# A change to a kernel

A Trainium2 kernel in raw Bass for eight cores. Each change is traced through the code before it is run; then its result is given, and at the end why.

## The inputs

From the reference program:

~~~python
D_MODEL = 1024
BATCH = 4
SEQ = 4096
DEPTH = 1
PLE_DIM = 256
HEAD_DIM = 64
DILATED_CFG = ((128, 1), (512, 4), (2048, 16))
N_GROUPS = 3
HEADS_PER_GROUP = 8
ATT_HEADS = N_GROUPS * HEADS_PER_GROUP
ATT_QKV = ATT_HEADS * HEAD_DIM
ATT_OUT = HEADS_PER_GROUP * HEAD_DIM
ROT_DIM = HEAD_DIM // 4
ROPE_THETA = 500000.0
GLA_HEADS = 4
GLA_DK = 128
GLA_DV = 256
GLA_KEY = GLA_HEADS * GLA_DK
GLA_VAL = GLA_HEADS * GLA_DV
GLA_GATE_RANK = 16
GLA_TAU = 16.0
GLA_CHUNK = 64
EPS = 1e-6
IN_SPLITS = (ATT_QKV, ATT_QKV, ATT_QKV, ATT_OUT,
             GLA_KEY, GLA_KEY, GLA_VAL, GLA_GATE_RANK, GLA_VAL,
             D_MODEL, D_MODEL)
IN_COLS = sum(IN_SPLITS)
def setup_inputs(seed: int = 0) -> dict:
    key = jax.random.key(seed)
    ks = jax.random.split(key, 18)
    f32 = jnp.float32
    def nrm(k, shape, fan_in):
        return jax.random.normal(k, shape, f32) * (fan_in ** -0.5)
    def gain(k, shape):
        return 1.0 + 0.1 * jax.random.normal(k, shape, f32)
    return {
        "x": jax.random.normal(ks[0], (BATCH, SEQ, D_MODEL), f32),
        "p": jax.random.normal(ks[1], (DEPTH, BATCH, SEQ, PLE_DIM), f32),
        "positions": jnp.broadcast_to(jnp.arange(SEQ, dtype=jnp.int32), (BATCH, SEQ)),
        "norm_g": gain(ks[2], (DEPTH, D_MODEL)),
        "w_in": nrm(ks[3], (DEPTH, D_MODEL, IN_COLS), D_MODEL),
        "qk_norm_q": gain(ks[4], (DEPTH, HEAD_DIM)),
        "qk_norm_k": gain(ks[5], (DEPTH, HEAD_DIM)),
        "gla_gate_w2": nrm(ks[6], (DEPTH, GLA_GATE_RANK, GLA_KEY), GLA_GATE_RANK),
        "gla_gate_b": 0.1 * jax.random.normal(ks[7], (DEPTH, GLA_KEY), f32),
        "gla_norm_g": gain(ks[8], (DEPTH, GLA_DV)),
        "w_att_proj": nrm(ks[9], (DEPTH, ATT_OUT, D_MODEL), ATT_OUT),
        "w_gla_proj": nrm(ks[10], (DEPTH, GLA_VAL, D_MODEL), GLA_VAL),
        "w_out": nrm(ks[11], (DEPTH, D_MODEL, D_MODEL), D_MODEL),
        "ple_norm_g": gain(ks[12], (DEPTH, D_MODEL)),
        "w_ple_gate": nrm(ks[13], (DEPTH, D_MODEL, D_MODEL), D_MODEL),
        "w_ple": nrm(ks[14], (DEPTH, PLE_DIM, D_MODEL), PLE_DIM),
    }
~~~

## The kernel

This version passes the check below. Parts that the changes do not touch are left out, as marked.

~~~python
import numpy as np
import ml_dtypes
import concourse.bass as bass
import concourse.mybir as mybir
from concourse.bass_utils import run_bass_kernel_spmd
F32 = mybir.dt.float32
BF16 = mybir.dt.bfloat16
I32 = mybir.dt.int32
AF = mybir.ActivationFunctionType
ALU = mybir.AluOpType
AX = mybir.AxisListType
NPBF = ml_dtypes.bfloat16
D = 1024
T = 2048
NT = T // 128
EPS = 1e-6
C_QA, C_KA, C_VA, C_ZA, C_QG, C_KG, C_VG, C_GLR, C_ZG, C_GA, C_GB = (
# ... lines 18 to 41 left out
        self.J = B - 16 // d
# ... lines 43 to 78 left out
def group_columns(g):
    if g < 2:
        gi = GROUPS[g + 1][1]
# ... lines 82 to 95 stand in the diff
        self.count = 0
        self.dram(nc)
        self.sbuf()
        self.banks = [nc.alloc_psum_tensor("bank%d" % i, [128, 512], F32).ap() for i in range(8)]
        self.bankb = [b.bitcast(BF16) for b in self.banks]
    def dram(self, nc):
        def din(name, shape, dt):
            return nc.dram_tensor(name, list(shape), dt, kind="ExternalInput").ap()
        self.xs = din("xs", [4096, D], F32)
        self.posb = din("posb", [128, NB], I32)
        self.invf = din("invf", [128, 8], F32)
        self.pT_d = din("pT", [256, T], F32)
        self.cbf_d = din("cbf", [128, 13 * 128], BF16)
        self.trif_d = din("trif", [128, 128], F32)
        self.ng_d = din("ng", [128, D], F32)
        self.png_d = din("png", [128, D], F32)
        self.gq_d = din("gqb", [128, 64], F32)
# ... lines 113 to 119 stand in the diff
        self.w_out = din("w_out", [D, D], F32)
        self.w_pg = din("w_pg", [D, D], F32)
        self.w_ple = din("w_ple", [256, D], F32)
        self.out_d = nc.dram_tensor("out", [T, D], F32, kind="ExternalOutput").ap()
        self.scru = nc.dram_tensor("scru", [T, D], BF16, kind="Internal").ap()
        self.scr = {4: nc.dram_tensor("scr4", [T, 520], BF16, kind="Internal").ap(),
                    16: nc.dram_tensor("scr16", [T, 520], BF16, kind="Internal").ap()}
    def alloc(self, name, shape, dt):
        nbytes = int(np.prod(shape[1:])) * (4 if dt in (F32, I32) else 2)
        off = (self.top + 63) // 64 * 64
        self.top = off + nbytes
        assert self.top <= 229344, ("SBUF overflow", self.top)
        self.count += 1
        return self.nc.alloc_sbuf_tensor_at("%s_%d" % (name, self.count), list(shape), dt, offset=off).ap()
    def ring(self, name, n, shape, dt):
        return [self.alloc(name, shape, dt) for _ in range(n)]
    def sbuf(self):
# ... lines 137 to 142 left out
        dead = self.top
        self.trif = self.alloc("trif", [128, 128], F32)
# ... lines 145 to 151 stand in the diff
        self.top = dead
        self.pTb = [self.alloc("pTb", [128, T], BF16)]
        assert self.top <= end
        self.top = end
        self.hTo = self.alloc("hTo", [128, 8, T], BF16)
        self.hTh = self.alloc("hTh", [128, 8, T], BF16)
# ... lines 158 to 187 left out
    def sbuf_gla(self, tables, base):
        first = self.wbuf[0].rearrange("p c n -> p (c n)")
        second = self.wbuf[1].rearrange("p c n -> p (c n)")
        self.Wkg = second[:, 0:4096].rearrange("p (c n) -> p c n", c=8)
        self.Wqg = second[:, 4096:8192].rearrange("p (c n) -> p c n", c=8)
        self.ktT = [second[:, 8192 + k * 512:8192 + (k + 1) * 512] for k in range(8)]
        self.Wvg = self.uaT.rearrange("p c t -> p (c t)").rearrange("p (c n) -> p c n", c=8)
# ... lines 195 to 208 stand in the diff
        self.xn = [qt[:, 2 * k:2 * k + 2].rearrange("p a i t -> p (a i t)") for k in (2, 3)]
        late = self.alloc("late", [128, 2, 1024], BF16)
        self.U = self.alloc("U", [128, 4, 256], F32)
        vg = self.alloc("vg", [128, 2, 1024], BF16)
# ... lines 213 to 219 stand in the diff
        self.ss3 = self.alloc("ss", [128, 4], F32)
        self.Sb = [late[:, k] for k in range(2)]
        self.vg = [vg[:, k] for k in range(2)]
        self.ubb = [ubb[:, k] for k in range(2)]
# ... lines 224 to 226 left out
        self.ktk = [self.ktk4[k // 4][:, k % 4] for k in range(8)]
# ... lines 228 to 237 left out
        self.kf = self.alloc("kf", [128, NB, 8], F32)
        self.sinT = self.alloc("sinT", [128, NB, 8], F32)
# ... lines 240 to 248 stand in the diff
    def sbuf_merge(self, base, limit):
# ... lines 250 to 254 left out
        self.sg = self.ring("sg", 2, [128, 512], F32)
# ... lines 256 to 261 left out
        self.yT = self.alloc("yT", [128, 8, T], BF16)
# ... lines 263 to 268 left out
    def sbuf_final(self, base, limit):
# ... lines 270 to 283 left out
        self.junk5 = self.alloc("junk", [128, D], BF16)
# ... lines 285 to 287 left out
    def hsrc(self, L0, n, step, c):
        src, s = (self.hTh, L0) if L0 < T else (self.hTo, L0 - T)
        return src[:, c, s:s + (n - 1) * step + 1:step]
SIGNALS = (
    "cbf_in", "ngb_in", "w2_in", "const_b", "pos_in", "x_in0", "x_in1", "x_in2", "x_in3", "wgl_in", "wk_in", "wq_in", "wv_in", "w1_in", "w2_in0", "w2_in1", "w2_in2",
    "x_sq", "x_ln", "x_rs", "xn", "x_tr", "hT",
    "posf", "ang", "angstep", "angle", "table",
# ... lines 295 to 301 stand in the diff
    "m_in0", "m_in1", "m_in2", "big_in", "png_in", "y_ps", "sg", "y1", "y2", "yT",
# ... lines 303 to 309 left out
def sp_gla(nc, m, s):
# ... lines 311 to 326 stand in the diff
        sp.dma_start(out=dst, in_=src).then_inc(s["const_b"], 16)
    for t in range(8, 32):
        x_load(t)
    sp.wait_ge(s["k_ps"], 32)
    sp.wait_ge(s["q_ps"], 16)
    sp.dma_start(out=m.posi, in_=m.posb).then_inc(s["pos_in"], 16)
    sp.dma_start(out=m.invt, in_=m.invf).then_inc(s["pos_in"], 16)
def sp_attention(nc, m, s):
    sp = nc.sync
# ... lines 336 to 362 left out
    sp = nc.sync
    sp.wait_ge(s["z_ps"], 48)
    sp.dma_start(out=m.pngb, in_=m.png_d).then_inc(s["png_in"], 16)
    for J in range(NT):
        if J >= 3:
            sp.wait_ge(s["x1"], 2 * (J - 2))
        sp.dma_start(out=m.xt5[J % 3], in_=m.xs[T + J * 128:T + (J + 1) * 128, :]).then_inc(s["xr_in%d" % (J % 3)], 16)
# ... lines 370 to 377 left out
def attn_project(nc, m, s, b, tile, col, done):
    pe = nc.tensor
    W = m.wbuf[b.gidx % 2][:, :, col:col + 512]
# ... lines 381 to 384 left out
        mm = pe.matmul(m.banks[tile % 3], lhsT=m.hsrc(b.L0, 128, b.d, c), rhs=W[:, c, :], start=(c == 0), stop=(c == 7))
    mm.then_inc(s[done], 1)
def pe_attention(nc, m, s):
# ... lines 388 to 437 left out
        J = b.J
# ... lines 439 to 449 left out
        bank = m.banks[6 + st]
# ... lines 451 to 471 left out
    for i, a, b, c, e in iterations():
# ... lines 473 to 504 left out
        if NB <= i < NB + 3:
            if i == NB:
                pe.wait_ge(s["w2_in2"], 96)
# ... lines 508 to 511 left out
def unit_tokens(m, u):
    src, b = (m.hTh, 3 - u // 4) if u < 16 else (m.hTo, (u - 16) // 4)
    return [src[:, c, b * 512:(b + 1) * 512] for c in range(8)]
def unit_tile(u):
    return (u // 4) % 2 * 4 + u % 4
def pe_gla(nc, m, s):
    pe = nc.tensor
# ... lines 519 to 525 stand in the diff
        pv = m.bankb[x_bank(t)].rearrange("p (c t) -> p c t", t=128)
        for c in range(8):
            x = pe.transpose(out=pv[:, c, :], in_=m.xn_of(t)[:, c * 128:(c + 1) * 128], identity=m.ident)
        x.then_inc(s["x_tr"], 1)
    def gate_rows(g, bank):
        if g >= 6:
            pe.wait_ge(s["ktT"], 4 * g)
# ... lines 533 to 548 stand in the diff
        bank = m.banks[(1, 3)[u % 2] if u < 16 else 1]
        if u >= 17:
            pe.wait_ge(s["ktT"], u)
# ... lines 552 to 558 stand in the diff
        for c in range(8):
            mm = pe.matmul(bank, lhsT=m.Wkg[:, c, h * 128:(h + 1) * 128], rhs=hs[c], start=(c == 0), stop=(c == 7))
        mm.then_inc(s["k_ps"], 1)
    def q_proj(u):
        h = u % 4
        bank = m.banks[3 if u < 20 else 0]
        if 17 <= u < 20:
            pe.wait_ge(s["qtT"], u - 16)
        if u == 16:
            pe.wait_ge(s["ktT"], 16)
            pe.wait_ge(s["wq_in"], 32)
        if u >= 20:
            pe.wait_ge(s["ef"], u + 1)
        hs = unit_tokens(m, u)
        for c in range(8):
            mm = pe.matmul(bank, lhsT=m.Wqg[:, c, h * 128:(h + 1) * 128], rhs=hs[c], start=(c == 0), stop=(c == 7))
        mm.then_inc(s["q_ps"], 1)
    def k_transposes(u):
        bank = (2, 5)[u % 2] if u < 16 else 2
        tv = m.bankb[bank][:, 0:512].rearrange("p (i t) -> p i t", t=128)
        pe.wait_ge(s["ktT"], u + 1)
        if u >= 17:
            pe.wait_ge(s["ktk"], u)
# ... lines 582 to 590 stand in the diff
        t.then_inc(s["kt_ps"], 1)
# ... lines 592 to 598 stand in the diff
            it, i = 3 - k // 4, k % 4
            mm = pe.matmul(m.banks[6 + c % 2], lhsT=m.xg[k][:, c * 128:(c + 1) * 128], rhs=m.kd[it][i],
                           start=(k == 0), stop=(k == 15))
        mm.then_inc(s["gt_ps"], 1)
    def halo_state(c):
# ... lines 604 to 609 stand in the diff
                           skip_group_check=True)
        mm.then_inc(s["s_ps"], 1)
    def values(j):
        for half in range(2):
# ... lines 614 to 618 left out
            for c in range(8):
                mm = pe.matmul(m.banks[3 + half], lhsT=m.hTo[:, c, j * 128:(j + 1) * 128],
                               rhs=m.Wvg[:, c, half * 512:(half + 1) * 512], start=(c == 0), stop=(c == 7))
            mm.then_inc(s["v_ps"], 1)
    def inner(j):
# ... lines 624 to 630 left out
        for h in range(4):
            u = 16 + 4 * n + h
            mm = pe.matmul(m.banks[5][:, h * 128:(h + 1) * 128], lhsT=m.ktT[unit_tile(u)][:, i * 128:(i + 1) * 128],
                           rhs=m.qtT[unit_tile(u)][:, i, :], start=True, stop=True)
        mm.then_inc(s["att_ps"], 1)
    def state_sum(j):
        n, i = j // 4, j % 4
        pe.wait_ge(s["ktk"], 16 + 4 * n + 4)
        for hp in range(2):
            pe.wait_ge(s["vg"], 2 * j + hp + 1)
            for hh in range(2):
                h = 2 * hp + hh
                mm = pe.matmul(m.banks[3 + hp][:, hh * 256:(hh + 1) * 256], lhsT=m.ktk[4 * (n % 2) + i][:, h, :],
                               rhs=m.vg[j % 2][:, h * 256:(h + 1) * 256], start=True, stop=True)
            mm.then_inc(s["kv_ps"], 1)
    def outputs(j):
# ... lines 647 to 649 left out
        for hp in range(2):
            if j == 0:
                pe.wait_ge(s["gt"], 8)
            else:
                pe.wait_ge(s["ubb"], 4 * (j - 1) + 2 * hp + 2)
            for hh in range(2):
# ... lines 656 to 662 left out
                mm = pe.matmul(reg, lhsT=m.am[j % 2][:, h, :], rhs=m.vg[j % 2][:, h * 256:(h + 1) * 256],
                               start=False, stop=True)
            mm.then_inc(s["o_ps"], 1)
# ... lines 666 to 673 stand in the diff
        elif j >= 1:
            pe.wait_ge(s["ubT"], j)
        uv = m.bankb[4 if j == 14 else 2].rearrange("p (c t) -> p c t", t=128)
        for c in range(8):
            t = pe.transpose(out=uv[:, c, :], in_=m.ubb[j % 2][:, c * 128:(c + 1) * 128], identity=m.ident)
# ... lines 679 to 698 stand in the diff
    for x in range(4):
        u = 16 + x
        if x >= 1:
            logits(u)
# ... lines 703 to 708 stand in the diff
            x_transposes(X_STEPS[17 + x][0])
        if x >= 1:
            k_proj(u)
            halo_state(2 * x - 1)
# ... lines 713 to 719 stand in the diff
    halo_state(7)
    k_transposes(19)
    for j in range(16):
# ... lines 723 to 730 left out
        inner(j)
# ... lines 732 to 743 stand in the diff
            attn_project(nc, m, s, ALLB[0], ALLB[0].kt, 512, "k_mm")
# ... lines 745 to 750 stand in the diff
        outputs(j)
        if j < 12:
            q_proj(u)
# ... lines 754 to 756 left out
def z_product(nc, m, s, k):
    pe = nc.tensor
    tg, which, fc = Z_TILES[k]
    W = m.Wzg if which == "g" else m.Wza
    if k >= 8:
        pe.wait_ge(s["sz"], k - 7)
    for c in range(8):
        mm = pe.matmul(m.banks[k % 8], lhsT=W[:, c, fc * 128:(fc + 1) * 128],
# ... lines 765 to 773 left out
def pe_merge(nc, m, s):
    pe = nc.tensor
    for it in range(32):
# ... lines 777 to 784 left out
        B = [m.banks[(4 * it + k) % 8] for k in range(4)]
        for p, (poff, nk, goff) in enumerate(((0, 4, 4), (12, 8, 20))):
            if it >= 2:
                if p == 0:
                    pe.wait_ge(s["y1"], it - 1)
                else:
                    pe.wait_ge(s["y2"], it - 1)
# ... lines 792 to 797 left out
            if it >= 2:
                pe.wait_ge(s["sg"], 2 * (it - 2) + p + 1)
            for c in range(8):
                mm = pe.matmul(B[2 * p + 1], lhsT=wt[:, goff + c, :], rhs=m.hTo[:, c, tok], start=(c == 0), stop=(c == 7))
# ... lines 802 to 810 stand in the diff
            for c in range(8):
                mm = pe.matmul(m.banks[2 * (J % 2) + half], lhsT=m.yT[:, c, J * 128:(J + 1) * 128],
                               rhs=m.Wo[:, c, half * 512:(half + 1) * 512], start=(c == 0), stop=(c == 7))
            mm.then_inc(s["o_mm"], 1)
# ... lines 815 to 822 left out
    def ple(J):
        for half in range(2):
            if J >= 2:
                pe.wait_ge(s["sg5m"], 2 * (J - 2) + half + 1)
            for c in range(2):
                mm = pe.matmul(m.banks[4 * (J % 2) + half], lhsT=m.pTb[c][:, J * 128:(J + 1) * 128],
                               rhs=m.Wpl[:, c, half * 512:(half + 1) * 512], start=(c == 0), stop=(c == 1))
            mm.then_inc(s["ple_mm"], 1)
    def gate(J):
        pe.wait_ge(s["xnT"], J + 1)
        for half in range(2):
            if J >= 2:
                pe.wait_ge(s["sg5"], 2 * (J - 2) + half + 1)
            for c in range(8):
                mm = pe.matmul(m.banks[4 * (J % 2) + 2 + half], lhsT=m.xnT[J][:, c, :],
                               rhs=m.Wpg[:, c, half * 512:(half + 1) * 512], start=(c == 0), stop=(c == 7))
            mm.then_inc(s["pg_mm"], 1)
    for J in range(NT):
# ... lines 841 to 850 left out
    for J in range(1, NT):
# ... lines 852 to 861 left out
def act_turns(nc, m, s, lo, hi):
# ... lines 863 to 870 left out
    for i, a, b, c, e in iterations():
# ... lines 872 to 905 left out
        if a is not None and not a.halo:
            act.wait_ge(s["q_mm"], a.m + 1)
            act.wait_ge(s["ssq"], a.n + a.m)
            act.activation(out=m.sqs[(a.n + a.m + 1) % 2], in_=m.banks[a.qt % 3], func=AF.Square, scale=0.125).then_inc(
                s["sqq"], 1)
def act_exp(nc, m, s, c, st):
    act = nc.scalar
    act.wait_ge(s["scores"], 2 * c.m + st + 1)
    for which in range(2):
# ... lines 915 to 917 left out
        act.activation(out=m.PT[e % 4], in_=m.banks[4 + which], func=AF.Exp, scale=0.125).then_inc(s["ex"], 1)
def act_gla(nc, m, s):
# ... lines 920 to 931 stand in the diff
        act.activation(out=col, in_=col, func=AF.Exp, scale=-0.5).then_inc(s["x_rs"], 1)
    def sines():
        for k, dst in enumerate((m.sinT, m.cosT)):
            act.wait_ge(s["angle"], k + 1)
            act.activation(out=dst, in_=m.angr[k], func=AF.Sin).then_inc(s["table"], 1)
# ... lines 937 to 943 stand in the diff
        if u >= 2:
            act.wait_ge(s["ek"], u - 1)
# ... lines 946 to 952 stand in the diff
        ef, h = m.ef[u % 2], u % 4
        act.wait_ge(s["cum"], u + 1)
        if u >= 2:
            act.wait_ge(s["ktT"], u - 1)
        if u < 16:
            act.wait_ge(s["nr"], u + 1)
            act.activation(out=m.ek[u % 2], in_=ef, func=AF.Exp, scale=1.0 / 16, bias=m.nr[u // 4 + 1][:, h:h + 1]).then_inc(
                s["ek"], 1)
            return
        act.activation(out=m.ek[u % 2], in_=ef, func=AF.Exp, scale=1.0 / 16).then_inc(s["ek"], 1)
        act.wait_ge(s["ek"], u + 1)
        n = (u - 16) // 4
        act.activation(out=m.dec[:, h, 4 * n:4 * n + 4], in_=ef[:, 127:512:128], func=AF.Exp, scale=-1.0 / 16).then_inc(
            s["dec"], 1)
        act.wait_ge(s["dec"], u - 15)
        act.activation(out=ef, in_=ef, func=AF.Exp, scale=-1.0 / 16).then_inc(s["eq"], 1)
# ... lines 969 to 981 left out
    def states(j):
        for h in range(4):
# ... lines 984 to 987 left out
            act.activation(out=m.Sb[j % 2][:, h * 256:(h + 1) * 256], in_=m.U[:, h, :], func=AF.Copy,
                           scale=m.dec[:, h, j:j + 1]).then_inc(s["Sb"], 1)
    def norms(j):
        for h in range(4):
            act.wait_ge(s["o_ps"], 2 * j + h // 2 + 1)
            if h == 0 and j >= 1:
# ... lines 994 to 1000 stand in the diff
        act.wait_ge(s["oln"], j + 1)
# ... lines 1002 to 1017 stand in the diff
        u = 16 + x
        if x >= 1:
            gate(u)
        decays(u)
# ... lines 1022 to 1025 left out
    for half in range(2):
        act.wait_ge(s["s_ps"], 8)
        act.wait_ge(s["u0"], half + 1)
        act.activation(out=m.Sb[1][:, half * 512:(half + 1) * 512], in_=m.banks[4 + half], func=AF.Copy).then_inc(s["sb0"], 1)
    for j in range(16):
        u = 20 + j
# ... lines 1032 to 1049 stand in the diff
    for k in range(48):
        act.wait_ge(s["z_ps"], k + 1)
# ... lines 1052 to 1058 left out
    for it in range(32):
# ... lines 1060 to 1064 left out
def act_final(nc, m, s):
# ... lines 1066 to 1068 left out
    def stats(J):
        col = m.ss5[:, J:J + 1]
        act.wait_ge(s["x1"], 2 * J + 2)
        if J >= 1:
            act.wait_ge(s["f_sq"], J)
        act.activation(out=m.junk5, in_=m.x1[J], func=AF.Square, accum_out=col).then_inc(s["f_sq"], 1)
        act.wait_ge(s["f_sq"], J + 1)
        act.activation(out=col, in_=col, func=AF.Sqrt, scale=1.0 / D, bias=EPS).then_inc(s["f_root"], 1)
# ... lines 1077 to 1087 left out
    for J in range(NT):
# ... lines 1089 to 1095 left out
    for J in range(1, NT):
# ... lines 1097 to 1143 left out
def dve_turns(nc, m, s, lo, hi):
# ... lines 1145 to 1157 left out
        bank = m.banks[tile % 3].rearrange("p (h e) -> p h e", e=64)
# ... lines 1159 to 1187 left out
        J = c.J
# ... lines 1189 to 1198 left out
    for i, a, b, c, e in iterations():
# ... lines 1200 to 1242 left out
        if i == 2:
            v.wait_ge(s["u_st1"], 128)
        if c is not None and c.d == 1:
# ... lines 1246 to 1259 stand in the diff
        v.tensor_copy(out=m.hT_of(t), in_=m.bankb[x_bank(t)].rearrange("p (c t) -> p c t", t=128)).then_inc(s["hT"], 1)
    def sums(u):
        ef, h = m.ef[u % 2], u % 4
        v.wait_ge(s["sp"], u + 1)
        if u < 16:
            v.tensor_tensor_scan(out=ef, data0=ef, data1=ef, initial=0.0, op0=ALU.add, op1=ALU.max).then_inc(s["cum"], 1)
# ... lines 1266 to 1268 left out
            v.scalar_tensor_tensor(out=m.nr[u // 4 + 1][:, h:h + 1], in0=ef[:, 511:512], scalar=-1.0 / 16,
                                   in1=m.nr[u // 4][:, h:h + 1], op0=ALU.mult, op1=ALU.add).then_inc(s["nr"], 1)
        else:
            v.tensor_tensor_scan(out=ef, data0=m.rmask, data1=ef, initial=0.0, op0=ALU.mult, op1=ALU.add).then_inc(s["cum"], 1)
    def keys(u):
        bank = m.banks[(1, 3)[u % 2] if u < 16 else 1]
        v.wait_ge(s["k_ps"], u + 1)
        v.wait_ge(s["ek"], u + 1)
        if u >= 8:
            v.wait_ge(s["kt_ps"], u - 7)
        if u >= 24:
            v.wait_ge(s["att_ps"], 4 * ((u - 24) // 4) + 4)
        v.tensor_tensor(out=m.ktT[unit_tile(u)], in0=bank, in1=m.ek[u % 2], op=ALU.mult).then_inc(s["ktT"], 1)
    def queries(u):
        bank = m.banks[3 if u < 20 else 0]
        v.wait_ge(s["q_ps"], u - 15)
        v.wait_ge(s["eq"], u - 15)
# ... lines 1286 to 1292 stand in the diff
    def key_rows(u):
        bank = (2, 5)[u % 2] if u < 16 else 2
        h = u % 4
        tv = m.bankb[bank][:, 0:512].rearrange("p (i t) -> p i t", t=128)
        v.wait_ge(s["kt_ps"], u + 1)
        if u < 16:
            dst = m.kd4[u // 4][:, :, h * 128:(h + 1) * 128]
        else:
            dst = m.ktk4[(u // 4) % 2][:, :, h, :]
        if u >= 24:
            v.wait_ge(s["kv_ps"], 2 * (4 * ((u - 24) // 4) + 4))
        v.tensor_copy(out=dst, in_=tv).then_inc(s["ktk"], 1)
# ... lines 1305 to 1310 left out
    def states(j):
        for h in range(4):
# ... lines 1313 to 1318 left out
            else:
# ... lines 1320 to 1322 left out
                v.scalar_tensor_tensor(out=m.U[:, h, :], in0=m.U[:, h, :], scalar=m.dec[:, h, j - 1:j], in1=kv,
                                       op0=ALU.mult, op1=ALU.add).then_inc(s["U"], 1)
    def out_norm(j):
        v.wait_ge(s["ors"], j + 1)
        if j >= 2:
            v.wait_ge(s["ub_ps"], j - 1)
        for h in range(4):
            v.scalar_tensor_tensor(out=m.ubb[j % 2][:, h * 256:(h + 1) * 256],
                                   in0=m.banks[6 + h // 2][:, (h % 2) * 256:(h % 2 + 1) * 256],
                                   scalar=m.ss3[:, h:h + 1], in1=m.gnb, op0=ALU.mult, op1=ALU.mult).then_inc(s["ubb"], 1)
    def out_rows(j):
        v.wait_ge(s["ub_ps"], j + 1)
        if j >= 2:
# ... lines 1336 to 1341 stand in the diff
    rows(0)
    normalise(3)
# ... lines 1344 to 1356 stand in the diff
            rows(t)
        for t in X_STEPS[2 + u]:
            normalise(t)
    for x in range(4):
# ... lines 1361 to 1375 left out
        for t in X_STEPS[18 + x]:
            normalise(t)
    key_rows(19)
# ... lines 1379 to 1381 left out
            s["u0"], 1)
# ... lines 1383 to 1406 stand in the diff
            dve_positions(nc, m, s)
# ... lines 1408 to 1414 left out
def dve_z(nc, m, s):
    v = nc.vector
    v.wait_ge(s["ua"], 16)
    v.wait_ge(s["u_in"], 256)
    for k, (tg, which, fc) in enumerate(Z_TILES):
        v.wait_ge(s["sz"], k + 1)
        if which == "g":
            dst = m.ubtok(fc, tg)
            v.tensor_tensor(out=dst, in0=dst, in1=m.sz[k % 2].rearrange("p (k t) -> p k t", t=128), op=ALU.mult).then_inc(
                s["z_out"], 1)
        else:
            dst = m.uaT[:, fc, tg * 512:(tg + 1) * 512]
            v.tensor_tensor(out=dst, in0=dst, in1=m.sz[k % 2], op=ALU.mult).then_inc(s["z_out"], 1)
def dve_merge(nc, m, s):
# ... lines 1429 to 1431 left out
    for it in range(32):
        fc, tg = it // 4, it % 4
        B = [m.banks[(4 * it + k) % 8] for k in range(4)]
# ... lines 1435 to 1439 left out
        v.tensor_tensor(out=m.sg[1], in0=B[2], in1=m.sg[1], op=ALU.mult).then_inc(s["y2"], 1)
# ... lines 1441 to 1444 left out
def dve_final(nc, m, s):
# ... lines 1446 to 1450 left out
        col = m.ss5[:, J:J + 1]
# ... lines 1452 to 1458 left out
    for J in range(NT):
# ... lines 1460 to 1469 left out
    for J in range(NT):
        for half in range(2):
            hc = slice(half * 512, (half + 1) * 512)
            sg = m.sg5[J % 2][:, hc]
# ... lines 1474 to 1479 left out
            v.tensor_tensor(out=m.o5[J % 2][:, hc], in0=sg, in1=m.x1[J][:, hc], op=ALU.add).then_inc(s["of"], 1)
# ... lines 1481 to 1485 left out
def columns(m, c0, c1, col, width):
    return m.w_in[c0 * 128:c1 * 128, col:col + width].rearrange("(c p) n -> p c n", p=128)
def pool_gla(nc, m, s):
    pool = nc.gpsimd
    pool.dma_start(out=m.Wgl, in_=columns(m, 0, 8, C_GLR, 16)).then_inc(s["wgl_in"], 16)
    pool.wait_ge(s["x_in1"], 16)
    for k in range(4):
        pool.dma_start(out=m.Wkg[:, 2 * k:2 * k + 2, :], in_=columns(m, 2 * k, 2 * k + 2, C_KG, 512)).then_inc(s["wk_in"], 16)
    for k in range(2):
        pool.wait_ge(s["k_ps"], 2 * k + 1)
        pool.dma_start(out=m.Wqg[:, 4 * k:4 * k + 4, :], in_=columns(m, 4 * k, 4 * k + 4, C_QG, 512)).then_inc(s["wq_in"], 16)
    for k in range(4):
        pool.wait_ge(s["k_ps"], 2 * k + 5)
        c, col = 4 * (k % 2), 512 * (k // 2)
        pool.dma_start(out=m.Wvg[:, c:c + 4, col:col + 512], in_=columns(m, c, c + 4, C_VG + col, 512)).then_inc(s["wv_in"], 16)
    pool.wait_ge(s["gt_ps"], 8)
    for j in range(16):
        if j < 6:
            pool.wait_ge(s["v_ps"], 2 * j + 2)
            o, col = ((512, C_KA + 1024), (1024, C_VA + 1024), (0, C_QA + 1024))[j // 2]
            c = 4 * (j % 2)
            pool.dma_start(out=m.wbuf[0][:, c:c + 4, o:o + 512], in_=columns(m, c, c + 4, col, 512)).then_inc(s["w1_in"], 16)
# ... lines 1508 to 1512 left out
def pool_attention(nc, m, s):
# ... lines 1514 to 1516 left out
    for g in range(3):
# ... lines 1518 to 1521 left out
        for p in range(6):
            pool.wait_ge(s["k_mm"], first.n + 2 * p + 1)
            o, col = group_columns(g)[p // 2]
# ... lines 1525 to 1539 left out
        for (nch, off), src in zip(FC_PART, srcs):
# ... lines 1541 to 1559 left out
    for J in range(NT):
# ... lines 1561 to 1585 left out
def _other_gain(g):
    return np.tile(np.concatenate([np.ones(16, np.float32), g[16:]]), 2).astype(np.float32)
_CACHE = {}
def _prep_inputs(x, p, positions, norm_g, w_in, qk_norm_q, qk_norm_k, gla_gate_w2, gla_gate_b,
                 gla_norm_g, w_att_proj, w_gla_proj, w_out, ple_norm_g, w_ple_gate, w_ple):
    blocks, NB = _blocks()
# ... lines 1592 to 1600 stand in the diff
        "png": np.ascontiguousarray(np.broadcast_to(ple_norm_g[0][None, :], (128, D))),
        "gqb": np.ascontiguousarray(np.broadcast_to(qk_norm_q[0][None, :], (128, 64))),
# ... lines 1603 to 1609 stand in the diff
    }
    in_maps = []
    for core in range(8):
        b, hf = core // 2, core % 2
        cbf, tri = _host_consts(hf)
        xs = np.zeros((4096, D), np.float32)
# ... lines 1616 to 1643 left out
~~~

## The check

Each version is built for the chip and then run in the instruction-level simulator with its race detector on. The run must end, and the outputs must be finite and agree with the reference within bounds. A version can fail by a data race, a semaphore race, a deadlock, NaN or inf, wrong values, a read of memory that it has not written, or a refusal by the build. The simulator fills memory that was never written with NaN and refuses most reads of bytes that still belong to an earlier tile. The race detector takes semaphore waits and drains, with what follows from them, as order. Queue order serves between TensorE's matmuls and transposes, except in the row-tile case below; on another engine it does not order a compute instruction's write after an earlier compute instruction's read, whatever the distance. It also counts as data races, when nothing orders them, two engines on one PSUM bank and 32-partition quadrant, reads included; two matmuls from different row tiles of one tiling mode into one bank and quadrant; and two Pool instructions in which different Q7 cores both read or both write the same 16 partitions, the cores being counted from each operand's start partition. A wait on an engine's compute instruction covers its earlier compute instructions. Most reads of SBUF or PSUM bytes last written under another tensor's name are refused, padding included.

## Change 1, to the kernel above

~~~diff
--- before.py
+++ after.py
@@ -82,14 +82,10 @@
         return ((0, C_QA + gi * 512), (512, C_KA + gi * 512), (1024, C_VA + gi * 512))
     return ((0, C_ZG), (512, C_ZG + 512), (1024, C_ZA))
 X_ORDER = [j for b in (3, 2, 1, 0) for j in range(4 * b, 4 * b + 4)] + list(range(16, 32))
-X_STEPS = ([[0, 1, 2, 3]] + [[4, 5], [6, 7]] + [[t] for t in range(8, 22)] + [[22, 23], [24, 25], [26, 27], []]
-           + [[28], [29], [30], [31], []])
-def x_slot(t):
-    return t % 4 if t < 28 else t % 2
-X_BEFORE = [max([p for p in range(t) if x_slot(p) == x_slot(t)], default=None) for t in range(32)]
-X_USES = [sum(1 for p in range(t) if x_slot(p) == x_slot(t)) for t in range(32)]
+X_STEPS = ([[0, 1, 2, 3]] + [[4, 5], [6, 7]] + [[t] for t in range(8, 18)] + [[18, 19], [20, 21], [22, 23], [24, 25]]
+           + [[26, 27], [28, 29], [30, 31], [], []])
 def x_bank(t):
-    return 6 + t % 2 if t < 22 else 2
+    return 6 + t % 2 if t < 26 else 2
 class Memory:
     def __init__(self, nc):
         self.nc = nc
@@ -113,7 +109,9 @@
         self.gk_d = din("gkb", [128, 64], F32)
         self.gqk_d = din("gqk", [128, 2], F32)
         self.gn_d = din("gnb", [128, 256], F32)
-        self.w2_d = din("w2aug", [32, 512], F32)
+        self.w2_d = din("w2rep", [128, 512], F32)
+        self.parts_d = din("parts", [128, 3], F32)
+        self.gb_d = din("gbT", [128, 4], F32)
         self.w_in = din("w_in", [D, 10256], F32)
         self.w_pa = din("w_pa", [512, D], F32)
         self.w_pb = din("w_pb", [D, D], F32)
@@ -145,7 +143,10 @@
         self.gqb = self.alloc("gqb", [128, 64], F32)
         self.gkb = self.alloc("gkb", [128, 64], F32)
         self.gnb = self.alloc("gnb", [128, 256], F32)
-        self.w2aug = self.alloc("w2aug", [32, 512], F32)
+        self.w2rep = self.alloc("w2rep", [128, 512], F32)
+        self.parts = self.alloc("parts", [128, 3], F32)
+        self.gbT = self.alloc("gbT", [128, 4], F32)
+        self.negb = self.alloc("negb", [128, 4], F32)
         self.gqk = self.alloc("gqk", [128, 2], F32)
         self.gprod = self.alloc("gprod", [128, 1], F32)
         end = self.top
@@ -195,14 +196,16 @@
         self.top = tables
         self.xg = [first[:, k * 1024:(k + 1) * 1024] for k in range(12)] + self.ring("xg", 4, [128, D], BF16)
         self.xt = self.ring("xt", 2, [128, D], F32)
+        self.rmask = self.alloc("rmask", [128, 512], BF16)
         assert self.top <= base
         self.top = base
         self.ef = self.ring("ef", 2, [128, 512], F32)
         self.ek = self.ring("ek", 2, [128, 512], F32)
-        self.glr = self.alloc("glr", [32, 512], F32)
-        self.rmask = self.alloc("rmask", [128, 512], BF16)
+        self.glr = self.alloc("glr", [128, 512], BF16)
+        self.w2s = self.alloc("w2s", [128, 512], BF16)
         self.ktk4 = self.ring("ktk", 2, [128, 4, 4, 128], BF16)
         self.Wgl = self.alloc("Wgl", [128, 8, 16], BF16)
+        self.Wglr = self.alloc("Wglr", [128, 8, 128], BF16)
         self.ngb = self.alloc("ngb", [128, D], F32)
         qt = self.alloc("qtT", [128, 8, 4, 128], BF16)
         self.qtT = [qt[:, k] for k in range(8)]
@@ -213,7 +216,6 @@
         am = self.alloc("am", [128, 2, 512], BF16)
         ubst = self.alloc("ubst", [128, 2, 8, 128], BF16)
         ubb = self.alloc("ubb", [128, 2, 1024], BF16)
-        self.junk3 = self.alloc("junk", [128, 256], BF16)
         self.dec = self.alloc("dec", [128, 4, 16], F32)
         self.ss1 = self.alloc("ssx", [128, 32], F32)
         self.nr = self.ring("nr", 5, [128, 4], F32)
@@ -240,9 +242,7 @@
         self.cosT = self.alloc("cosT", [128, NB, 8], F32)
         assert self.top <= self.xbase + 24576 + 16384
     def xn_of(self, t):
-        if t < 16:
-            return self.xg[X_ORDER[t]]
-        return self.xn[t % 2] if t < 28 else self.xg[12 + t % 4]
+        return self.xg[X_ORDER[t]] if t < 16 else self.xn[t % 2]
     def hT_of(self, t):
         j = X_ORDER[t]
         return (self.hTh if j < 16 else self.hTo)[:, :, (j % 16) * 128:(j % 16 + 1) * 128]
@@ -295,7 +295,7 @@
     "v_one", "k_mm", "v_mm", "q_mm", "k_free", "v_free", "q_free", "sqk", "sqq", "ssq", "lnv", "rs", "rt1", "rt2",
     "gtab", "rot", "tr", "kT", "qT", "scores", "ex", "pv", "pvA_out", "pvB_out", "rl", "uab", "ua_tr", "ua", "gprod",
     "st_out0", "st_out1", "st_out2", "nat_in0", "nat_in1", "nat_in2",
-    "u_st0", "u_st1", "u_in", "g_zero", "glr_ps", "glr", "lgt_ps", "ef",
+    "u_st0", "u_st1", "u_in", "g_zero", "w2part", "negb", "wglr", "glr_ps", "glr", "glrd", "glrb", "glrc", "lgt_ps", "ef",
     "sp", "cum", "nr", "ek", "eq", "dec", "k_ps", "q_ps", "ktT", "qtT", "kt_ps", "ktk", "gt_ps", "gt", "s_ps", "u0", "sb0",
     "U", "Sb", "v_ps", "vg", "att_ps", "am", "kv_ps", "o_ps", "osq", "oln", "ors", "ubb", "ub_ps", "ubT",
     "z_ps", "sz", "z_out",
@@ -311,16 +311,18 @@
     sp = nc.sync
     def x_load(t):
         j = X_ORDER[t]
-        if X_BEFORE[t] is not None:
-            sp.wait_ge(s["xn"], X_BEFORE[t] + 1)
-        sp.dma_start(out=m.xt[x_slot(t)], in_=m.xs[j * 128:(j + 1) * 128, :]).then_inc(s["x_in%d" % x_slot(t)], 16)
+        if t >= 4:
+            sp.wait_ge(s["xn"], t - 3)
+        sp.dma_start(out=m.xt[t % 4], in_=m.xs[j * 128:(j + 1) * 128, :]).then_inc(s["x_in%d" % (t % 4)], 16)
+    for dst, src in ((m.w2rep, m.w2_d), (m.parts, m.parts_d), (m.gbT, m.gb_d)):
+        sp.dma_start(out=dst, in_=src).then_inc(s["w2_in"], 16)
     x_load(0)
     x_load(1)
     sp.dma_start(out=m.cbf, in_=m.cbf_d).then_inc(s["cbf_in"], 16)
     sp.dma_start(out=m.ngb, in_=m.ng_d).then_inc(s["ngb_in"], 16)
     x_load(2)
     x_load(3)
-    sp.dma_start(out=m.w2aug, in_=m.w2_d).then_inc(s["w2_in"], 16)
+    sp.wait_ge(s["wk_in"], 32)
     for t in range(4, 8):
         x_load(t)
     for dst, src in ((m.trif, m.trif_d), (m.gqb, m.gq_d), (m.gkb, m.gk_d), (m.gqk, m.gqk_d), (m.gnb, m.gn_d)):
@@ -519,7 +521,7 @@
     pe.wait_ge(s["cbf_in"], 16)
     def x_transposes(t):
         pe.wait_ge(s["xn"], t + 1)
-        if t >= 22:
+        if t >= 26:
             pe.wait_ge(s["hT"], t)
         elif t >= 2:
             pe.wait_ge(s["hT"], t - 1)
@@ -533,16 +535,16 @@
         hT_wait(pe, s, min(4 * g + 4, 32))
         hs = unit_tokens(m, 4 * g)
         for c in range(8):
-            mm = pe.matmul(bank[0:16, :], lhsT=m.Wgl[:, c, :], rhs=hs[c], start=(c == 0), stop=(c == 7))
+            mm = pe.matmul(bank, lhsT=m.Wglr[:, c, :], rhs=hs[c], start=(c == 0), stop=(c == 7))
         mm.then_inc(s["glr_ps"], 1)
     def logits(u):
         h = u % 4
-        pe.wait_ge(s["glr"], u // 4 + 1)
+        pe.wait_ge(s["glrc"], u // 4 + 1)
         if u >= 1:
             pe.wait_ge(s["ef"], u)
         if u >= 21:
             pe.wait_ge(s["qtT"], u - 16)
-        pe.matmul(m.banks[0], lhsT=m.w2aug[:, h * 128:(h + 1) * 128], rhs=m.glr, start=True, stop=True).then_inc(
+        pe.matmul(m.banks[0], lhsT=m.w2s[:, h * 128:(h + 1) * 128], rhs=m.glr, start=True, stop=True).then_inc(
             s["lgt_ps"], 1)
     def k_proj(u):
         h = u % 4
@@ -552,7 +554,7 @@
         elif u >= 2:
             pe.wait_ge(s["ktT"], u - 1)
         if u >= 20 and u % 4 == 0:
-            pe.wait_ge(s["glr"], u // 4 + 1)
+            pe.wait_ge(s["glrd"], u // 4 + 1)
         if u == 0:
             pe.wait_ge(s["wk_in"], 64)
         hs = unit_tokens(m, u)
@@ -582,9 +584,7 @@
         elif u >= 2:
             pe.wait_ge(s["ktk"], u - 1)
         if 16 <= u < 20:
-            pe.wait_ge(s["hT"], min(26 + 2 * (u - 16), 28))
-        if u == 20:
-            pe.wait_ge(s["hT"], 29)
+            pe.wait_ge(s["hT"], min(30 + 2 * (u - 16), 32))
         src = m.ktT[unit_tile(u)]
         for i in range(4):
             t = pe.transpose(out=tv[:, i, :], in_=src[:, i * 128:(i + 1) * 128], identity=m.ident)
@@ -592,7 +592,7 @@
     def halo_rows(c):
         if c == 0:
             pe.wait_ge(s["ktk"], 16)
-            pe.wait_ge(s["hT"], 22)
+            pe.wait_ge(s["hT"], 26)
         if c >= 2:
             pe.wait_ge(s["gt"], c - 1)
         for k in range(16):
@@ -604,6 +604,7 @@
         pe.wait_ge(s["gt"], c + 1)
         if c == 0:
             pe.wait_ge(s["wv_in"], 64)
+            pe.wait_ge(s["glrd"], 5)
         for h in range(4):
             mm = pe.matmul(m.banks[4 + h // 2][:, (h % 2) * 256:(h % 2 + 1) * 256], lhsT=m.GT[c % 2][:, h * 128:(h + 1) * 128],
                            rhs=m.Wvg[:, c, h * 256:(h + 1) * 256], start=(c == 0 and h % 2 == 0), stop=(c == 7),
@@ -666,8 +667,6 @@
     def out_transposes(j):
         pe.wait_ge(s["ubb"], 4 * j + 4)
         pe.wait_ge(s["ktk"], min(20 + j + 1, 32))
-        if j < 3:
-            pe.wait_ge(s["hT"], 30 + j)
         if j == 14:
             pe.wait_ge(s["vg"], 32)
             pe.wait_ge(s["U"], 60)
@@ -679,20 +678,20 @@
         t.then_inc(s["ub_ps"], 1)
     for t in X_STEPS[0]:
         x_transposes(t)
-    pe.wait_ge(s["wgl_in"], 16)
+    pe.wait_ge(s["wglr"], 1)
     gate_rows(0, m.banks[4])
-    pe.wait_ge(s["g_zero"], 3)
-    pe.wait_ge(s["w2_in"], 16)
+    k_proj(0)
+    pe.wait_ge(s["w2part"], 7)
     logits(0)
-    k_proj(0)
     for u in range(16):
+        if u >= 1:
+            k_proj(u)
         logits(u + 1)
         if u % 4 == 2:
             if u >= 6:
-                pe.wait_ge(s["glr"], u // 4 + 1)
+                pe.wait_ge(s["glrd"], u // 4 + 1)
             gate_rows(u // 4 + 1, m.banks[4])
         if u >= 1:
-            k_proj(u)
             k_transposes(u - 1)
         for t in X_STEPS[1 + u]:
             x_transposes(t)
@@ -703,6 +702,7 @@
         if x == 0:
             k_proj(u)
             k_transposes(15)
+            q_proj(u)
         halo_rows(2 * x)
         if X_STEPS[17 + x]:
             pe.wait_ge(s["ktk"], 16 + max(0, x - 1))
@@ -713,7 +713,8 @@
         halo_rows(2 * x + 1)
         if X_STEPS[17 + x]:
             x_transposes(X_STEPS[17 + x][1])
-        q_proj(u)
+        if x >= 1:
+            q_proj(u)
         halo_state(2 * x)
         if x >= 1:
             k_transposes(u - 1)
@@ -732,12 +733,7 @@
         if j < 12:
             logits(u)
             k_proj(u)
-        if j < 15:
-            state_sum(j)
-        for t in X_STEPS[21 + j] if j < 4 else ():
-            pe.wait_ge(s["ktk"], 20 + j)
-            x_transposes(t)
-        if j == 13:
+        if j == 12:
             pe.wait_ge(s["w1_in"], 96)
             pe.wait_ge(s["qtT"], 16)
             pe.wait_ge(s["ef"], 32)
@@ -745,6 +741,8 @@
         if j == 14:
             pe.wait_ge(s["ktT"], 32)
             attn_project(nc, m, s, ALLB[0], ALLB[0].vt, 1024, "v_mm")
+        if j < 15:
+            state_sum(j)
         if j == 15:
             pe.wait_ge(s["ubT"], 14)
             attn_project(nc, m, s, ALLB[1], ALLB[1].kt, 512, "k_mm")
@@ -802,9 +800,12 @@
             mm.then_inc(s["y_ps"], 1)
 def pe_final(nc, m, s):
     pe = nc.tensor
-    pe.wait_ge(s["yT"], 32)
     pe.wait_ge(s["big_in"], 176)
+    pe.wait_ge(s["y2"], 31)
+    pe.wait_ge(s["sg"], 62)
     def out_proj(J):
+        if J % 4 == 0:
+            pe.wait_ge(s["yT"], 29 + J // 4)
         for half in range(2):
             if J >= 2:
                 pe.wait_ge(s["x1"], 2 * (J - 2) + half + 1)
@@ -920,12 +921,10 @@
     act = nc.scalar
     def stats(t):
         col = m.ss1[:, t:t + 1]
-        act.wait_ge(s["x_in%d" % x_slot(t)], 16 * (X_USES[t] + 1))
-        if 18 <= t < 28:
+        act.wait_ge(s["x_in%d" % (t % 4)], 16 * (t // 4 + 1))
+        if t >= 18:
             act.wait_ge(s["x_tr"], t - 1)
-        elif t >= 28:
-            act.wait_ge(s["gt_ps"], 8)
-        act.activation(out=m.xn_of(t), in_=m.xt[x_slot(t)], func=AF.Square, accum_out=col).then_inc(s["x_sq"], 1)
+        act.activation(out=m.xn_of(t), in_=m.xt[t % 4], func=AF.Square, accum_out=col).then_inc(s["x_sq"], 1)
         act.wait_ge(s["x_sq"], t + 1)
         act.activation(out=col, in_=col, func=AF.Ln, scale=1.0 / D, bias=EPS).then_inc(s["x_ln"], 1)
         act.wait_ge(s["x_ln"], t + 1)
@@ -937,7 +936,7 @@
     def gate_rows(g, bank):
         act.wait_ge(s["glr_ps"], g + 1)
         act.wait_ge(s["lgt_ps"], 4 * g)
-        act.activation(out=m.glr[0:16, :], in_=bank[0:16, :], func=AF.Copy).then_inc(s["glr"], 1)
+        act.activation(out=m.glr, in_=bank, func=AF.Copy).then_inc(s["glr"], 1)
     def gate(u):
         ef = m.ef[u % 2]
         act.wait_ge(s["lgt_ps"], u + 1)
@@ -946,7 +945,9 @@
         if u >= 18:
             act.wait_ge(s["qtT"], u - 17)
             act.wait_ge(s["dec"], u - 17)
-        act.activation(out=ef, in_=m.banks[0], func=AF.Exp, scale=-1.0).then_inc(s["ef"], 1)
+        if u == 0:
+            act.wait_ge(s["negb"], 1)
+        act.activation(out=ef, in_=m.banks[0], func=AF.Exp, scale=-1.0, bias=m.negb[:, u % 4:u % 4 + 1]).then_inc(s["ef"], 1)
         act.wait_ge(s["ef"], u + 1)
         act.activation(out=ef, in_=ef, func=AF.Ln, bias=1.0).then_inc(s["sp"], 1)
     def decays(u):
@@ -994,7 +995,9 @@
                 act.wait_ge(s["ubb"], 4 * j)
             if 4 * j + h >= 1:
                 act.wait_ge(s["osq"], 4 * j + h)
-            act.activation(out=m.junk3, in_=m.banks[6 + h // 2][:, (h % 2) * 256:(h % 2 + 1) * 256], func=AF.Square,
+            if h == 0 and j >= 2:
+                act.wait_ge(s["ub_ps"], j - 1)
+            act.activation(out=m.ubb[j % 2][:, h * 256:(h + 1) * 256], in_=m.banks[6 + h // 2][:, (h % 2) * 256:(h % 2 + 1) * 256], func=AF.Square,
                            accum_out=m.ss3[:, h:h + 1]).then_inc(s["osq"], 1)
         act.wait_ge(s["osq"], 4 * j + 4)
         act.activation(out=m.ss3, in_=m.ss3, func=AF.Ln, scale=1.0 / 256, bias=EPS).then_inc(s["oln"], 1)
@@ -1002,16 +1005,15 @@
         act.activation(out=m.ss3, in_=m.ss3, func=AF.Exp, scale=-0.5).then_inc(s["ors"], 1)
     for t in range(4):
         stats(t)
-    act.wait_ge(s["g_zero"], 3)
     gate_rows(0, m.banks[4])
     gate(0)
     stats(4)
     stats(5)
     for u in range(16):
+        decays(u)
         gate(u + 1)
         if u % 4 == 2:
             gate_rows(u // 4 + 1, m.banks[4])
-        decays(u)
         for t in X_STEPS[2 + u]:
             stats(t)
     for x in range(4):
@@ -1032,18 +1034,16 @@
         if j < 12 and j % 4 == 0:
             gate_rows(5 + j // 4, m.banks[1])
         values(j)
+        if j == 14:
+            sines()
         if j < 12:
             gate(u)
             decays(u)
         if j < 15:
             states(j)
-        for t in X_STEPS[22 + j] if j < 4 else ():
-            stats(t)
         if j == 15:
             act_turns(nc, m, s, 0, 1)
         norms(j)
-        if j == 13:
-            sines()
 def act_z(nc, m, s):
     act = nc.scalar
     act.wait_ge(s["rot"], NB)
@@ -1246,14 +1246,44 @@
             merged(c, 1)
 def dve_gla(nc, m, s):
     v = nc.vector
-    v.memset(m.glr, 1.0).then_inc(s["g_zero"], 1)
     v.memset(m.rmask, 1.0).then_inc(s["g_zero"], 1)
     v.memset(m.nr[0], 0.0).then_inc(s["g_zero"], 1)
-    v.wait_ge(s["g_zero"], 3)
+    v.wait_ge(s["g_zero"], 2)
     v.memset(m.rmask[:, 0:512:128], 0.0).then_inc(s["g_zero"], 1)
+    def weight_parts():
+        high = m.ek[0].bitcast(BF16)[:, 0:512]
+        mid = m.ek[1].bitcast(BF16)[:, 0:512]
+        v.wait_ge(s["w2_in"], 48)
+        v.tensor_scalar(out=m.negb, in0=m.gbT, scalar1=-1.0, scalar2=None, op0=ALU.mult).then_inc(s["negb"], 1)
+        v.tensor_copy(out=high, in_=m.w2rep).then_inc(s["w2part"], 1)
+        v.wait_ge(s["w2part"], 1)
+        v.tensor_tensor(out=m.ef[0], in0=m.w2rep, in1=high, op=ALU.subtract).then_inc(s["w2part"], 1)
+        v.wait_ge(s["w2part"], 2)
+        v.tensor_copy(out=mid, in_=m.ef[0]).then_inc(s["w2part"], 1)
+        v.wait_ge(s["w2part"], 3)
+        v.tensor_tensor(out=m.ef[1], in0=m.ef[0], in1=mid, op=ALU.subtract).then_inc(s["w2part"], 1)
+        v.tensor_scalar(out=m.w2s, in0=high, scalar1=m.parts[:, 0:1], scalar2=None, op0=ALU.mult).then_inc(s["w2part"], 1)
+        v.wait_ge(s["w2part"], 5)
+        v.scalar_tensor_tensor(out=m.w2s, in0=mid, scalar=m.parts[:, 1:2], in1=m.w2s, op0=ALU.mult, op1=ALU.add).then_inc(
+            s["w2part"], 1)
+        v.wait_ge(s["w2part"], 6)
+        v.scalar_tensor_tensor(out=m.w2s, in0=m.ef[1], scalar=m.parts[:, 2:3], in1=m.w2s, op0=ALU.mult, op1=ALU.add).then_inc(
+            s["w2part"], 1)
+    def gate_parts(g, bank):
+        rest = m.w2rep
+        if g == 0:
+            v.wait_ge(s["w2part"], 7)
+        v.wait_ge(s["glr"], g + 1)
+        v.tensor_tensor(out=rest[64:128, :], in0=bank[64:128, :], in1=m.glr[64:128, :], op=ALU.subtract).then_inc(
+            s["glrd"], 1)
+        v.wait_ge(s["glrd"], g + 1)
+        v.tensor_copy(out=m.glr[64:128, :], in_=rest[64:128, :]).then_inc(s["glrb"], 1)
+        v.wait_ge(s["glrb"], g + 1)
+        v.tensor_tensor(out=m.glr[96:128, :], in0=rest[96:128, :], in1=m.glr[96:128, :], op=ALU.subtract).then_inc(
+            s["glrc"], 1)
     def normalise(t):
         v.wait_ge(s["x_rs"], t + 1)
-        v.scalar_tensor_tensor(out=m.xn_of(t), in0=m.xt[x_slot(t)], scalar=m.ss1[:, t:t + 1], in1=m.ngb, op0=ALU.mult,
+        v.scalar_tensor_tensor(out=m.xn_of(t), in0=m.xt[t % 4], scalar=m.ss1[:, t:t + 1], in1=m.ngb, op0=ALU.mult,
                                op1=ALU.mult).then_inc(s["xn"], 1)
     def rows(t):
         v.wait_ge(s["x_tr"], t + 1)
@@ -1286,7 +1316,7 @@
         if u >= 24:
             v.wait_ge(s["o_ps"], 2 * (4 * ((u - 24) // 4) + 4))
         if u == 20:
-            v.wait_ge(s["x_tr"], 28)
+            v.wait_ge(s["x_tr"], 32)
         v.scalar_tensor_tensor(out=m.qtT[unit_tile(u)], in0=bank.rearrange("p (i t) -> p i t", t=128), scalar=128.0 ** -0.5,
                                in1=m.ef[u % 2].rearrange("p (i t) -> p i t", t=128), op0=ALU.mult, op1=ALU.mult).then_inc(
             s["qtT"], 1)
@@ -1336,6 +1366,10 @@
             v.wait_ge(s["u_st%d" % (j % 2)], 16 * (j // 2))
         uv = m.bankb[4 if j == 14 else 2].rearrange("p (c t) -> p c t", t=128)
         v.tensor_copy(out=m.ubst[j % 2], in_=uv).then_inc(s["ubT"], 1)
+    weight_parts()
+    v.wait_ge(s["wgl_in"], 16)
+    v.tensor_copy(out=m.Wglr.rearrange("p c (r n) -> p c r n", n=16),
+                  in_=m.Wgl.unsqueeze(2).to_broadcast([128, 8, 8, 16])).then_inc(s["wglr"], 1)
     v.wait_ge(s["ngb_in"], 16)
     for t in range(3):
         normalise(t)
@@ -1344,13 +1378,16 @@
     rows(1)
     rows(2)
     rows(3)
-    v.wait_ge(s["g_zero"], 4)
+    v.wait_ge(s["g_zero"], 3)
+    gate_parts(0, m.banks[4])
     sums(0)
     normalise(4)
     normalise(5)
     for u in range(16):
+        keys(u)
         sums(u + 1)
-        keys(u)
+        if u % 4 == 2:
+            gate_parts(u // 4 + 1, m.banks[4])
         if u >= 1:
             key_rows(u - 1)
         for t in X_STEPS[1 + u]:
@@ -1383,24 +1420,22 @@
     v.wait_ge(s["const_b"], 80)
     for j in range(16):
         u = 20 + j
+        if j < 12 and j % 4 == 0:
+            gate_parts(5 + j // 4, m.banks[1])
         if j >= 2:
             out_rows(j - 2)
+        if 1 <= j < 13:
+            key_rows(u - 1)
         if j >= 1:
             out_norm(j - 1)
-        if 1 <= j < 13:
-            key_rows(u - 1)
         band(j)
         if j < 12:
             sums(u)
             keys(u)
         if j < 15:
             states(j)
-        for t in X_STEPS[21 + j] if j < 4 else ():
-            rows(t)
         if j < 12:
             queries(u)
-        for t in X_STEPS[22 + j] if j < 4 else ():
-            normalise(t)
         if j == 15:
             dve_turns(nc, m, s, 0, 1)
         if j == 12:
@@ -1592,9 +1627,11 @@
     half = 8
     inv = np.power(np.float32(500000.0), -np.arange(half, dtype=np.float32) * np.float32(2.0) / np.float32(16)).astype(np.float32)
     invf = np.ascontiguousarray(np.broadcast_to(inv[None, :], (128, 8))).astype(np.float32)
-    w2aug = np.zeros((32, 512), np.float32)
-    w2aug[0:16] = gla_gate_w2[0]
-    w2aug[16] = gla_gate_b[0]
+    w2rep = np.zeros((128, 512), np.float32)
+    parts = np.zeros((128, 3), np.float32)
+    for row, part in ((0, 0), (16, 1), (32, 2), (64, 0), (80, 1), (96, 0)):
+        w2rep[row:row + 16] = gla_gate_w2[0]
+        parts[row:row + 16, part] = 1.0
     shared = {
         "invf": invf,
         "ng": np.ascontiguousarray(np.broadcast_to(norm_g[0][None, :], (128, D))),
@@ -1603,7 +1640,7 @@
         "gkb": np.ascontiguousarray(np.broadcast_to(qk_norm_k[0][None, :], (128, 64))),
         "gqk": np.ascontiguousarray(np.stack([_other_gain(qk_norm_q[0]), _other_gain(qk_norm_k[0])], axis=1)),
         "gnb": np.ascontiguousarray(np.broadcast_to(gla_norm_g[0][None, :], (128, 256))),
-        "w2aug": w2aug,
+        "w2rep": w2rep, "parts": parts, "gbT": np.ascontiguousarray(gla_gate_b[0].reshape(4, 128).T),
         "w_in": np.ascontiguousarray(w_in[0]), "w_pa": np.ascontiguousarray(w_att_proj[0]),
         "w_pb": np.ascontiguousarray(w_gla_proj[0]), "w_out": np.ascontiguousarray(w_out[0]),
         "w_pg": np.ascontiguousarray(w_ple_gate[0]), "w_ple": np.ascontiguousarray(w_ple[0]),
~~~

### Trace

1. Hunks in order.
 - `X_STEPS`, `x_bank`: tiles 0–31 finish at index 19, the slot is t % 4, bank 2 from t = 26.
 - DRAM inputs and SBUF: `w2rep`, `parts`, `gbT`, `negb`, `w2s`, `Wglr`, a `glr` of [128,512] bf16; `rmask` moves; `junk3` goes.
 - `xn_of`: only `xn[t % 2]` from 16 on.
 - Signals `w2part`, `negb`, `wglr`, `glrd`, `glrb`, `glrc`.
 - SP: three loads on `w2_in`, plus a new `wk_in` wait.
 - PE: gate rows 128 wide, `logits` on `w2s`, `k_proj` before `logits`, `q_proj(16)` earlier, x tiles out of the j loop, first attention product at j = 12, `state_sum` later, `yT` wait split.
 - ACT: bias in `gate`, squares into `ubb`, `sines` at j = 14.
 - DVE: `weight_parts`, `gate_parts`, reordering.
 - Host: split weight rows.

2. Slots and steps. The lengths are 1 + 2 + 10 + 4 + 5 = 22, so `X_STEPS[18 + x]` reaches index 21, which exists. Index 3 holds [8], 12 holds [17], 16 holds [24, 25], 17 holds [26, 27], 19 holds [30, 31]. `gate_rows(1)` at u = 2 needs `hT` 8; tiles 6 and 7 go through at u = 1. `gate_rows(4)` at u = 14 needs 20; tiles 20 and 21 go at u = 13. Both are reachable.

3. Does bank 6/7 or bank 2 collide? `halo_rows(0)` waits `hT` 26, which covers tiles 24 and 25, the last users of 6 and 7. Tile 26 on bank 2 waits `ktk` 16. `k_transposes(16)` runs at x = 1 after tiles 28 and 29 and waits `hT` 30; at x = 2 it is 32. Since `k_transposes(19)` also waits 32, the removed `hT` waits in `out_transposes` lose nothing.

4. `xn` lies over `qtT[4..7]`. `stats(t)` for t ≥ 18 waits `x_tr` t − 1, which covers tile t − 2. `queries(20)` writes tile 4 after `x_tr` 32. Closed.

5. `weight_parts` uses `ek` and `ef` as scratch. Counts: high 1, `ef[0]` 2, mid 3, `ef[1]` 4, `w2s` 5, 6, 7. Each reader waits for its producer: wait 5 covers `ef[1]`, wait 6 covers the previous `w2s`. ACT first writes `ef[0]` in `gate(0)` after `lgt_ps` 1, which follows PE's `w2part` 7. Rows 0, 16, 32 pair the high gate part with three weight parts; 64, 80 the middle; 96 the low. Rows 48–63 and 112–127 have zero weights. The arithmetic holds.

6. `gate_parts(g)`: `rest` = bank − high, `glr[64:128]` = bf16(rest), `glr[96:128]` = rest − mid. The waits on `glr`, `glrd` and `glrb` order these. Is `rest` overwritten while the preceding `glrc` instruction reads it? ACT's next `gate_rows` waits `lgt_ps` 4(g+1), whose logits waited `glrc` g + 1; DVE then waits `glr`. Ordered. Operands start in quadrant 2 or quadrant 3 together, and only one is in PSUM.

7. Bank 4: PE rewrites it after `glrd`, and `halo_state(0)` waits `glrd` 5, the fifth group. Bank 1: `k_proj(20)` waits `glrd` 6. Since `glrd` follows `glr`, both readers are covered.

8. Reordered u loop, by hand. u = 0: PE `k_proj(0)`, `logits(0)`, `logits(1)` waits `ef` 1; ACT `decays(0)` waits `cum` 1 and then `gate(1)`; DVE `keys(0)` waits `ek` 1, then `sums(1)` waits `sp` 2. u = 7: `k_proj(7)` waits `ktT` 6, `logits(8)` waits `glrc` 3, made by `gate_parts(2)` at u = 6. u = 15: `gate(16)` needs `glrc` 5 from u = 14. No cycle appears in the printed lines.

9. `norms(j)` writes squares into `ubb[j % 2]`. Its last reader is `out_transposes(j − 2)`, covered by `ub_ps` j − 1; `out_norm(j)` overwrites after `ors` j + 1. Closed.

10. Attention product at j = 12: `w1_in` 96 is the full six loads, while `qtT` 16 and `ef` 32 come from j = 11. `pe_final`: `y2` 31 and `sg` 62 cover it = 30 on banks 0–3; `yT` 29 + J // 4 matches it = 28 + tg. Other banks follow `x1`-dependent work, partly in unseen lines.

11. Space: `rmask` adds 1024 bytes before `base`. The size of that region is not printed, so no total can be formed.

12. DMA counts. `w2_in` 48 is the sum of all three loads. `x_in%d` has one load in flight per slot, because `x_load(t)` waits `xn` t − 3. What of `sp.wait_ge(s["wk_in"], 32)`? Pool issues `for k in range(4): pool.dma_start(out=m.Wkg[...]).then_inc(s["wk_in"], 16)` after one wait on `x_in1`, with no wait between the four. The semaphore ends at 64, and 32 is a middle value.

13. Can different increments meet that 32? The Trainium skill's DMA page states that a DMA's engines each post +1 independently, and that a wait on a partial count can be filled by a later DMA's early completions when two share a semaphore. With all four in flight, 32 can be two complete loads, or for instance 8 from each of four. So the increments that release SP are not determined. The Pool queue does not settle it: the DMA page says that completion is not ordered there.

14. Does something make it harmless? SP reads no `Wkg` bytes after the wait; it only delays `x_load(4)`, whose own order comes from `xn`. So no data is wrong, and values stay right. Yet the check lists a wait that different increments can meet as a failure by itself. PE's own `wk_in` wait is 64, the full total; every other printed wait on several DMAs in flight together is a total too (`wq_in` 32, `wv_in` 64, `const_b` 80, `w1_in` 96). This is the only partial one.

15. Weighing: the split gate arithmetic, bank handovers and reordering close on printed lines. The unseen region size leaves a small doubt about the build. The fault found is the `wk_in` 32 wait, present on every core near the start, before any later trouble could arise. The forecast is a semaphore race.

Verdict before the run: it fails with a semaphore race (chance of passing: 20 in 100).

### Result

The version failed with a semaphore race.

~~~text
SemaphoreRace: SP (I-184) waits for semaphore $110 s_wk_in >= 32, which can be met by Pool (I-17266) (incremented it to 16), Pool (I-17267) (incremented it to 32) and also by Pool (I-17268) (incremented it to 48), Pool (I-17269) (incremented it to 64): on hardware the wait may pass after either.
~~~

## Trying a fix

Steps 12 to 14 found this fault: SP (I-184) waits for 32 on s_wk_in, and Pool's I-17266 to I-17269, the four `Wkg` loads, can each supply the increments. The wait has to demand all four, 64, the count that `k_proj(0)` already uses.

~~~diff
--- before.py
+++ after.py
@@ -323,5 +323,5 @@
     x_load(2)
     x_load(3)
-    sp.wait_ge(s["wk_in"], 32)
+    sp.wait_ge(s["wk_in"], 64)
     for t in range(4, 8):
         x_load(t)
~~~

A wait for 64 leaves no increment of `wk_in` outside the count. It cannot deadlock: the four loads need only `x_in1` at 16, and SP issues `x_load(1)` before the wait. The main doubt is a fault hidden so far: `rmask` now lies in the tables region, and the load of `posi` waits for `k_ps` and `q_ps`, not `cum`. Whether they overlap rests on left-out lines, so passing is likely but not sure. Chance of passing: 80 in 100.

The patched version passed the check.

The pass confirms that a wait for all four loads, 64, removes the race, and the check finds no second fault; the patched version was not run on a chip. The patch cures the fault with more order than the change asked for: `x_load(4)` now also waits for the last two `Wkg` loads, so their overlap is given up. The doubt about `rmask` and `posi` guessed at left-out lines, and the check reported no fault there.

## Why change 1 failed

The rule that decides is that of a wait for at least a count on a semaphore that several DMAs raise: an increment that it does not count is safe only if it is ordered after the wait, or after the increments that the wait counted. Nothing orders the last two `Wkg` loads after either. The ground is the page that step 13 names. Before the change SP had no wait on this semaphore, and PE waited for the full total.

On a chip SP could pass early, but it reads no `Wkg` bytes after the wait. In the printed code `x_load` is ordered by `sp.wait_ge(s["xn"], t - 3)` and PE waited for 64. Only the moment of the loads would shift: likely no harm, not run.

The trace in hindsight. The forecast was right, and steps 12 to 14 decided it. Step 14 calls the wait a failure by itself; the check lists a semaphore race, and the message spells out that this is a wait which different increments can meet. Step 10 rested partly on left-out lines; the patched version keeps those waits and passed. Step 11's space doubt is settled, since the program was built.

To carry over. When a change adds a wait on a semaphore that several DMAs raise, check that the value is the total of all that can be in flight together. A middle value is safe only where each increment it does not count is ordered after the wait or after the increments it counts; otherwise the loads it means need a semaphore of their own.
